# Two transformer blocks: attention, ReLU-squared MLP, gated embedding, convolution, recurrence

A Trainium2 kernel in Tile, and a series of changes to it. Each change is traced through the code, then its result is given.

The kernel streams every weight matrix through one list, `subs`. `emit_dma` loads two k-tiles into a `raw` tile up to `LOOK_DMA - 1` steps ahead, `emit_split` cuts them into a high part `whi` and a low part `wlo`, and `emit_mm` forms three matmuls per product into a two-bank `acc` tile. Norms, attention heads and transposes are generators in the lanes `a`, `c` and `b`, which `tick` advances one step at a time after each product step, with `credit` limiting `c`, `b` and the queued vector operations `vops`. A unit marked `tail` keeps its last weight tiles in `held`, so that the first half of its output is evacuated before the second half's matmuls end. Semaphores are generated from the order in which the code writes and reads tiles, while `need` and the keys in `S` keep a read from being emitted before its write.

## The inputs

The reference program's inputs, by name, type and shape:

~~~text
x: float32 [1, 256, 2048]
p: float32 [1, 1, 256, 256]
pre_mix_norm: float32 [1, 2048]
w_in: float32 [1, 2048, 4608]
q_norm: float32 [1, 128]
k_norm: float32 [1, 128]
rel_pos_bias: float32 [1, 8, 15, 31]
w_o: float32 [1, 2048, 2048]
post_mix_norm: float32 [1, 2048]
pre_mlp_norm: float32 [1, 2048]
w_up: float32 [1, 2048, 8192]
w_down: float32 [1, 8192, 2048]
post_mlp_norm: float32 [1, 2048]
pre_ple_norm: float32 [1, 2048]
w_ple_gate: float32 [1, 2048, 2048]
w_ple_proj: float32 [1, 256, 2048]
post_ple_norm: float32 [1, 2048]
c_2: float32 [1, 2048]
ctx_2: float32 [1, 256, 2048]
c_ctx_2: float32 [2048]
w_mod_2: float32 [1, 2048, 12288]
b_mod_2: float32 [1, 12288]
norm_pre_mix_2: float32 [1, 2048]
norm_post_mix_2: float32 [1, 2048]
norm_pre_mlp_2: float32 [1, 2048]
norm_post_mlp_2: float32 [1, 2048]
w_in_2: float32 [1, 2048, 11264]
conv_dw_w_2: float32 [1, 31, 1024]
conv_dw_b_2: float32 [1, 1024]
conv_ln_g_2: float32 [1, 1024]
conv_ln_b_2: float32 [1, 1024]
conv_pw_w_2: float32 [1, 1024, 2048]
hgrn_lb_logits_2: float32 [2, 2, 1024]
hgrn_norm_g_2: float32 [1, 1024]
hgrn_out_w_2: float32 [1, 1024, 2048]
w_out_2: float32 [1, 2048, 2048]
mlp_w1_2: float32 [1, 2048, 8192]
mlp_w2_2: float32 [1, 8192, 2048]
~~~

## The kernel

This version passes the check below. Parts that the changes do not touch are left out, as marked.

~~~python
import math
from collections import deque
from contextlib import ExitStack
import numpy as np
import concourse.bacc as bacc
import concourse.bass as bass
import concourse.tile as tile
from concourse import bass_utils, mybir
from concourse._compat import with_exitstack
F32 = mybir.dt.float32
F32R = mybir.dt.float32r
U8 = mybir.dt.uint8
AF = mybir.ActivationFunctionType
ALU = mybir.AluOpType
AX = mybir.AxisListType
P = 128
T = 256
D = 2048
KT = D // P
FF = 8192
NB = 512
HD = 128
EPS = 1e-6
SCALE = 1.0 / math.sqrt(HD)
NEG = -1.0e30
GRID_W = 64
CONV_W = 31
LOOK_DMA = 7
LOOK_SPLIT = 3
CREDIT = 1.4
VEC_A = 16
VEC_M = 102
VEC_C = 14
COLS = {}
def _col_layout():
    off = 0
    for name, n in (
        ("pre_mix_norm", 16), ("pre_mlp_norm", 16), ("pre_ple_norm", 16),
        ("norm_pre_mix_2", 16), ("norm_pre_mlp_2", 16), ("norm_post_mix_2", 16), ("norm_post_mlp_2", 16), ("c_2", 16), ("c_ctx_2", 16),
        ("b_mod_2", 96), ("conv_dw_b_2", 8), ("conv_ln_g_2", 8), ("conv_ln_b_2", 8),
        ("hgrn_norm_g_2", 8), ("hgrn_lb_logits_2", 32), ("conv_dw_w_2", 8 * CONV_W),
# ... lines 42 to 45 left out
NCOLS = _col_layout()
class Lhs:
    def __init__(self):
        self.parts, self.ready = {}, set()
    def put(self, k0, hi, lo):
        for i in range(hi.shape[1]):
            self.parts[k0 + i] = (hi[:, i], lo[:, i])
    def __getitem__(self, kt):
        return self.parts[kt]
class Unit:
    def __init__(self, mode, w, lhs, evac=None, kts=None, first=True, last=True, ps=None, pre=None,
                 half=None, tail=False):
        self.mode, self.w, self.lhs, self.evac = mode, w, lhs, evac
# ... lines 59 to 62 left out
def tile_two_blocks(ctx: ExitStack, tc: tile.TileContext, a: dict):
    nc = tc.nc
    PS = bass.MemoryType.PSUM
    pool = lambda n, b, **kw: ctx.enter_context(tc.tile_pool(name=n, bufs=b, **kw))
# ... lines 67 to 82 left out
    def nm(s):
        cnt[0] += 1
        return f"{s}_{cnt[0]}"
    def slot(dt=F32):
        return big.tile([P, 4096], dt, tag="big", name=nm("big"))
    def slot8(dt=F32):
        return mid.tile([P, 2048], dt, tag="mid", name=nm("mid"))
    def t4(dt=F32):
        return tmp.tile([P, 1024], dt, tag="tmp", name=nm("tmp"))
    def t2():
        return t2p.tile([P, 512], F32, tag="t2", name=nm("t2"))
    def st(n):
        return stp.tile([P, 16], F32, tag="st", name=nm("st"))[:, 0:n]
    def bank():
        return msp.tile([P, 512], F32, tag="ms", name=nm("ms"))
    def lhs16(lhs):
        h, l = slot(F32R), slot(F32R)
        lhs.put(0, h.rearrange("p (k t) -> p k t", t=T), l.rearrange("p (k t) -> p k t", t=T))
        return lhs
    def lhs_pair(lhs, k0, t):
        s = t.rearrange("p (a k t) -> p a k t", a=2, t=T)
        lhs.put(k0, s[:, 0], s[:, 1])
        return s[:, 0], s[:, 1]
    def stt(out, in0, scalar, in1, op0=ALU.mult, op1=ALU.add):
        dve.scalar_tensor_tensor(out, in0, scalar, in1, op0=op0, op1=op1)
    def tt(out, in0, in1, op):
        dve.tensor_tensor(out=out, in0=in0, in1=in1, op=op)
    def ts(out, in0, s1, s2=None, op0=ALU.mult, op1=None):
        if op1 is None:
            dve.tensor_scalar(out, in0, s1, None, op0=op0)
        else:
            dve.tensor_scalar(out, in0, s1, s2, op0=op0, op1=op1)
    def actf(out, in_, func, **kw):
        act.activation(out=out, in_=in_, func=func, **kw)
    def f32(ap):
        return ap.bitcast(F32)
    cols = cp.tile([P, NCOLS], F32, name="cols")
    ident = cp.tile([P, P], F32, name="ident")
    ones = cp.tile([P, P], F32, name="ones")
    hmask = cp.tile([P, 14, 64], U8, name="hmask")
    nhalf = cp.tile([P, 1], F32, name="nhalf")
    modc = cp.tile([P, 128], F32, name="modc")
    silc = cp.tile([P, 32], F32, name="silc")
    lbt = cp.tile([P, 32], F32, name="lbt")
    sblk = cp.tile([P, 64], F32, name="sblk")
    def col(name, i=None):
        o, n = COLS[name]
        return cols[:, o:o + n] if i is None else cols[:, o + i:o + i + 1]
    lanes = {"a": deque(), "b": deque(), "c": deque()}
    credit = [0.0]
    def run_lane(k):
        q = lanes[k]
        if not q:
            return False
        try:
            credit[0] -= next(q[0]) or 0.0
        except StopIteration:
            q.popleft()
            return run_lane(k)
        return True
    def tick():
        credit[0] = max(min(credit[0] + CREDIT, CREDIT), -1.5)
        run_lane("a")
        for k in ("c", "b"):
            if credit[0] > 0:
                run_lane(k)
        n = 3 if len(vops) > 6 else 2
        while vops and n and (credit[0] > 0 or len(vops) > 4):
            vops.popleft()()
            credit[0] -= 0.67
            n -= 1
    def flush(ks="acb"):
        while any(run_lane(k) for k in ks):
            pass
    def need(lhs, kt):
        while kt not in lhs.ready:
            assert any(run_lane(k) for k in "acb"), "operand never made"
    def rms_pow(out, ss, n):
        tmpv = st(out.shape[1])
        ts(tmpv, ss, 1.0 / n, EPS, ALU.mult, ALU.add)
        pool_e.tensor_tensor(out=out, in0=tmpv, in1=nhalf.to_broadcast([P, out.shape[1]]), op=ALU.pow)
    def split_into(lhs, kt, src):
        hi, lo = lhs[kt]
        actf(hi, src, AF.Copy)
        tt(lo, src, f32(hi), ALU.subtract)
    def tr_block(src, b, lhs, s1, b1=None):
        for pr in range(2):
            pb = bank().rearrange("p (j t) -> p j t", j=2)
            for j in range(2):
                kt = 4 * b + 2 * pr + j
                for h in range(2):
                    pe.transpose(pb[:, j, h * P:(h + 1) * P], src[:, h, kt * P:(kt + 1) * P], ident)
            for j in range(2):
                kt = 4 * b + 2 * pr + j
                hi, lo = lhs[kt]
                if b1 is None:
                    actf(hi, pb[:, j], AF.Copy, scale=s1[:, kt:kt + 1])
                    stt(lo, pb[:, j], s1[:, kt:kt + 1], f32(hi), ALU.mult, ALU.subtract)
                else:
                    actf(hi, pb[:, j], AF.Identity, scale=s1[:, kt:kt + 1], bias=b1[:, kt:kt + 1])
                    y = t2()[:, 0:T]
                    if j == 0:
                        ts(y, pb[:, j], s1[:, kt:kt + 1], b1[:, kt:kt + 1], ALU.mult, ALU.add)
                    else:
                        actf(y, pb[:, j], AF.Identity, scale=s1[:, kt:kt + 1], bias=b1[:, kt:kt + 1])
                    tt(lo, y, f32(hi), ALU.subtract)
                lhs.ready.add(kt)
    nsl = lambda w, c0: w[:, c0:c0 + NB]
    subs = []
    def add(u):
        for i in range(0, len(u.kts), 2):
            subs.append((u, i, min(2, len(u.kts) - i)))
    raws, his, los = {}, {}, {}
    def emit_dma(i):
        u, k0, n = subs[i]
        raw = rawp.tile([P, 2, NB], F32, tag="raw", name=nm("raw"))
        r0 = u.kts[k0] * P
        nc.sync.dma_start(out=raw[:, 0:n], in_=u.w[r0:r0 + n * P, :].rearrange("(k p) n -> p k n", p=P))
        raws[i] = raw
    def emit_split(i):
        u, k0, n = subs[i]
        raw = raws.pop(i)
        hi = hip.tile([P, 2, NB], F32R, tag="whi", name=nm("whi"))
        lo = lop.tile([P, 2, NB], F32R, tag="wlo", name=nm("wlo"))
        actf(hi[:, 0:n], raw[:, 0:n], AF.Copy)
        tt(lo[:, 0:n], raw[:, 0:n], f32(hi[:, 0:n]), ALU.subtract)
        his[i], los[i] = hi, lo
    def emit_vec(i):
        u, k0, n = subs[i]
        u.evac(u, raws.pop(i), k0, n)
    def emit_mm(i):
        u, k0, n = subs[i]
        if k0 == 0:
            if u.pre is not None:
                u.pre()
            if u.first:
                u.ps["t"] = accp.tile([P, 1024], F32, tag="acc", name=nm("acc"))
        ps = u.ps["t"]
        held.append((his.pop(i), los.pop(i), [u.kts[k0 + j] for j in range(n)]))
        done = k0 + n == len(u.kts)
        tail = u.tail and k0 + 4 >= len(u.kts)
        if u.mode == "nat":
            for s in range(2):
                if s == 0:
                    nat_mm(u, ps, held[-1:], s)
                elif not tail:
                    nat_mm(u, ps, held, s)
                elif done:
                    u.half(ps, 0)
                    nat_mm(u, ps, held, s)
        else:
            hi, lo, kts = held[0]
            for j, kt in enumerate(kts):
                need(u.lhs, kt)
                xh, xl = u.lhs[kt]
                first, last = u.first and kt == u.kts[0], u.last and kt == u.kts[-1]
                for b in range(4):
                    o = ps[:, b * T:(b + 1) * T]
                    sl = slice(b * P, (b + 1) * P)
                    pe.matmul(o, lhsT=hi[:, j, sl], rhs=xh, start=first and b % 2 == 0, stop=False)
                    pe.matmul(o, lhsT=hi[:, j, sl], rhs=xl, start=False, stop=False)
                    pe.matmul(o, lhsT=lo[:, j, sl], rhs=xh, start=False, stop=last and b % 2 == 1)
        if not tail or done:
            held.clear()
        if done:
            credit[0] -= 1.2
            if u.half is not None:
                if not tail:
                    u.half(ps, 0)
                u.half(ps, 1)
            elif u.evac is not None:
                u.evac(ps)
    held = []
    def nat_mm(u, ps, parts, s):
        o = ps[:, s * NB:(s + 1) * NB]
        sl = slice(s * P, (s + 1) * P)
        for hi, lo, kts in parts:
            for j, kt in enumerate(kts):
                need(u.lhs, kt)
                xh, xl = u.lhs[kt]
                first, last = u.first and kt == u.kts[0], u.last and kt == u.kts[-1]
                pe.matmul(o, lhsT=xh[:, sl], rhs=hi[:, j], start=first, stop=False)
                pe.matmul(o, lhsT=xh[:, sl], rhs=lo[:, j], start=False, stop=False)
                pe.matmul(o, lhsT=xl[:, sl], rhs=hi[:, j], start=False, stop=last)
    rows = lambda ap: ap.rearrange("(s p) d -> p s d", p=P)
    H = {"x": slot().rearrange("p (s d) -> p s d", s=2), "dram": a["x"][0]}
    h, xin = H["x"], rows(a["x"][0])
    def spill():
        H["dram"] = drp.tile([T, D], F32, name=nm("xs"))
        pool_e.dma_start(out=rows(H["dram"]), in_=H["x"])
    def reload():
        H["x"] = slot().rearrange("p (s d) -> p s d", s=2)
        pool_e.dma_start(out=H["x"], in_=rows(H["dram"]))
    nc.sync.dma_start(out=ident, in_=a["ident"])
    nc.scalar.dma_start(out=cols, in_=a["cols"])
    def load_x(b):
        nc.sync.dma_start(out=h[:, :, b * NB:(b + 1) * NB], in_=xin[:, :, b * NB:(b + 1) * NB])
    dve.memset(ones, 1.0)
    dve.memset(nhalf, -0.5)
    lhs_in = lhs16(Lhs())
    def rowtile(dst, src, n):
        pool_e.dma_start(out=dst, in_=src.rearrange("(o n) -> o n", o=1).to_broadcast([P, n]))
    rstd0 = cp.tile([P, 2], F32, name="rstd0")
    rstd1 = cp.tile([P, 2], F32, name="rstd1")
    att = slot()
    qaT = att[:, 0:2048].rearrange("p (h t) -> p h t", h=8)
    kaT = att[:, 2048:2560].rearrange("p (h t) -> p h t", h=2)
    va = att[:, 2560:3072].rearrange("p (s c) -> p s c", s=2)
    tabs = att[:, 3072:4096].rearrange("p (k s d) -> p k s d", k=4, s=2)
    def start_task():
        ss = st(8)
        for b in range(4):
            tr_block(h, b, lhs_in, col("pre_mix_norm"))
            yield 0.0
        for b in range(4):
            for s in range(2):
                actf(t2(), h[:, s, b * NB:(b + 1) * NB], AF.Square, accum_out=ss[:, s * 4 + b:s * 4 + b + 1])
            if b == 1:
                yield 0.0
        s2 = st(2)
        dve.tensor_reduce(out=s2, in_=ss.rearrange("p (s b) -> p s b", s=2), axis=AX.X, op=ALU.add)
        rms_pow(rstd0, s2, D)
        yield 0.0
    def prep_task():
        for _ in range(8):
            yield 0.0
        silu_c()
        yield 0.1
        lg = col("hgrn_lb_logits_2").rearrange("p (d l h) -> p d l h", d=2, l=2)
        mx, e0, e1 = st(16), st(16), st(16)
        v = lambda x: x.rearrange("p (d h) -> p d h", d=2)
        tt(v(mx), lg[:, :, 0], lg[:, :, 1], ALU.max)
        tt(v(e0), lg[:, :, 0], v(mx), ALU.subtract)
        tt(v(e1), lg[:, :, 1], v(mx), ALU.subtract)
        actf(e0, e0, AF.Exp)
        actf(e1, e1, AF.Exp)
        tt(e1, e1, e0, ALU.add)
        dve.reciprocal(out=e1, in_=e1)
        tt(lbt[:, 0:16], e0, e1, ALU.mult)
        ts(lbt[:, 16:32], lbt[:, 0:16], -1.0, 1.0, ALU.mult, ALU.add)
        yield 0.6
        hm = t4()[:, 0:896].rearrange("p (l t) -> p l t", l=14)
        pool_e.dma_start(out=hm, in_=a["hmask"])
        for _ in range(4):
            yield 0.0
        dve.tensor_copy(hmask, hm)
        yield 1.0
        cs = t2().rearrange("p (k s d) -> p k s d", k=2, s=2)
        pool_e.dma_start(out=cs, in_=a["rope"])
        gq = t2()
        pool_e.dma_start(out=gq, in_=a["qkn"].rearrange("(o k) d -> o (k d)", o=1).to_broadcast([P, 512]))
        gq = gq.rearrange("p (k o d) -> p k o d", k=4, o=1)
        for _ in range(4):
            yield 0.0
        for k in range(4):
            tt(tabs[:, k], cs[:, k % 2], gq[:, k].to_broadcast([P, 2, HD]), ALU.mult)
        S["tabs"] = True
        yield 1.5
    lanes["a"].append(start_task())
    lanes["b"].append(prep_task())
    mixT = lhs16(Lhs())
    def ev_scaled(dst, ps, rstd):
        for s in range(2):
            actf(dst[:, s], ps[:, s * NB:(s + 1) * NB], AF.Copy, scale=rstd[:, s:s + 1])
    def norm_rope_task(nat, c0, nh, tab, dstT, key):
        x = nat[:, :, c0:c0 + nh * HD].rearrange("p s (h d) -> p s h d", d=HD)
        rot = t4().rearrange("p (s c) -> p s c", s=2)[:, :, 0:nh * HD].rearrange("p s (h d) -> p s h d", d=HD)
        tt(rot, x, x, ALU.mult)
        ss, rs = st(2 * nh), st(2 * nh)
        dve.tensor_reduce(out=ss.rearrange("p (s h) -> p s h", s=2), in_=rot, axis=AX.X, op=ALU.add)
        rms_pow(rs, ss, HD)
        yield 2.4
        rsb = rs.rearrange("p (s h o) -> p s h o", s=2, o=1)
        while "tabs" not in S:
            yield 0.0
        for s in range(2):
            tt(x[:, s], x[:, s], rsb[:, s].to_broadcast([P, nh, HD]), ALU.mult)
        yield 1.2
        cg, sg = tabs[:, tab], tabs[:, tab + 1]
        for s in range(2):
            xv = x[:, s].rearrange("p h (r i d) -> p h r i d", r=2, i=2)
            rv = rot[:, s].rearrange("p h (r i d) -> p h r i d", r=2, i=2)
            sv = sg[:, s].rearrange("p (o r i d) -> p o r i d", o=1, r=2, i=2)
            for i in range(2):
                tt(rv[:, :, :, i], xv[:, :, :, 1 - i], sv[:, :, :, i].to_broadcast([P, nh, 2, 32]), ALU.mult)
        yield 1.4
        for s in range(2):
            tt(x[:, s], x[:, s], cg[:, s:s + 1].to_broadcast([P, nh, HD]), ALU.mult)
            tt(x[:, s], x[:, s], rot[:, s], ALU.add)
        yield 2.4
        yield from tr_heads(nat, c0, nh, dstT, key)
    def tr_heads(nat, c0, nh, dstT, key):
        yield 0.0
        for p0 in range(0, nh, 2):
            pb = bank().rearrange("p (j t) -> p j t", j=2)
            for j in range(2):
                for s in range(2):
                    c = c0 + (p0 + j) * HD
                    pe.transpose(pb[:, j, s * P:(s + 1) * P], nat[:, s, c:c + HD], ident)
            actf(dstT[:, p0:p0 + 2], pb, AF.Copy)
            if p0 + 2 >= nh:
                S[key] = True
            yield 0.0
    def heads_task(hs, keys):
        n = len(hs)
        pt, ptT = {}, {}
        while any(k not in S for k in keys):
            yield 0.0
        for i in range(n + 2):
            if i >= 2:
                kt, _, _, v, _ = hs[i - 2]
                po = bank()[:, 0:T]
                w = ptT.pop(i - 2)
                for ks in range(2):
                    pe.matmul(po, lhsT=v[:, ks], rhs=w[:, ks], start=ks == 0, stop=ks == 1)
                split_into(mixT, kt, po)
                mixT.ready.add(kt)
            if 1 <= i <= n:
                w = pt.pop(i - 1)
                pb = bank().rearrange("p (k t) -> p k t", k=2)
                for ks in range(2):
                    for s in range(2):
                        pe.transpose(pb[:, ks, s * P:(s + 1) * P], w[:, s, ks * P:(ks + 1) * P], ident)
                wT = t2().rearrange("p (k t) -> p k t", k=2)
                actf(wT, pb, AF.Copy)
                ptT[i - 1] = wT
            if i < n:
                kt, qT, kT, v, bias = hs[i]
                pb = bank().rearrange("p (s k) -> p s k", s=2)
                for s in range(2):
                    pe.matmul(pb[:, s], lhsT=qT[:, s * P:(s + 1) * P], rhs=kT, start=True, stop=True)
                w = t2().rearrange("p (s k) -> p s k", s=2)
                src, sc = pb, SCALE
                if bias is not None:
                    row = lambda z: z.rearrange("p s (r c) -> p (s r) c", c=GRID_W)
                    stt(row(w), row(pb), SCALE, row(bias)[:, :, ::-1], ALU.mult, ALU.add)
                    src, sc = w, 1.0
                mx, sm = st(2), st(2)
                dve.tensor_reduce(out=mx, in_=src, axis=AX.X, op=ALU.max)
                ts(mx, mx, -sc)
                for s in range(2):
                    actf(w[:, s], src[:, s], AF.Exp, scale=sc, bias=mx[:, s:s + 1], accum_out=sm[:, s:s + 1])
                dve.reciprocal(out=sm, in_=sm)
                for s in range(2):
                    ts(w[:, s], w[:, s], sm[:, s:s + 1])
                pt[i] = w
            yield 1.5 if bias is None else 2.1
        S["heads", hs[0][0]] = True
    nats = {}
    def ev_qa(u):
        def f(ps):
            nat = t4().rearrange("p (s c) -> p s c", s=2)
            ev_scaled(nat, ps, rstd0)
            lanes["c"].append(norm_rope_task(nat, 0, 4, 0, qaT[:, 4 * u:4 * u + 4], ("q", u)))
        return f
    def ev_kva(ps):
        nat = t4().rearrange("p (s c) -> p s c", s=2)
        ev_scaled(nat, ps, rstd0)
        dve.tensor_copy(va, nat[:, :, 256:512])
        lanes["c"].append(norm_rope_task(nat, 0, 2, 2, kaT, "ka"))
        lanes["b"].append(heads_task([(i, qaT[:, i], kaT[:, i // 4], va[:, :, (i // 4) * HD:(i // 4 + 1) * HD], None)
                                      for i in range(8)], [("q", 0), ("q", 1), "ka"]))
    grp = {}
    def ev_b(g, which):
        def f(ps):
            if which == 0:
                while g == 1 and ("heads", 0) not in S:
                    assert run_lane("c") or run_lane("b")
                s = slot()
                grp[g] = dict(q=s[:, 0:1024].rearrange("p (h t) -> p h t", h=4),
                              k=s[:, 1024:2048].rearrange("p (h t) -> p h t", h=4),
                              v=s[:, 2048:3072].rearrange("p (s c) -> p s c", s=2),
                              m=s[:, 3072:3584].rearrange("p (s k) -> p s k", s=2))
                b8 = slot8()
                grp[g]["b"] = b8.rearrange("p (h s k) -> p h s k", h=4, s=2)
                t = a["bias_flip"]
                bv = b8.rearrange("p (h s r c) -> p h s r c", h=4, s=2, r=4)
                for hh in range(4):
                    for s in range(2):
                        for rl in range(2):
                            src = bass.AP(t.tensor, t.offset + (4 * g + hh) * 465 + (7 - 2 * s - rl) * 31 + 15 - 63,
                                          [[1, 64], [31, 4], [1, 64]])
                            pool_e.dma_start(out=bv[rl * 64:rl * 64 + 64, hh, s], in_=src)
                pool_e.dma_start(out=grp[g]["m"], in_=a["wmask"])
            gd = grp[g]
            if which == 2:
                ev_scaled(gd["v"], ps, rstd0)
                for hh in range(4):
                    tt(gd["b"][:, hh], gd["b"][:, hh], gd["m"], ALU.add)
                lanes["b"].append(heads_task([(8 + 4 * g + i, gd["q"][:, i], gd["k"][:, i],
                                               gd["v"][:, :, i * HD:(i + 1) * HD], gd["b"][:, i]) for i in range(4)],
                                             [(g, 0), (g, 1)]))
                return
            nat = t4().rearrange("p (s c) -> p s c", s=2)
            ev_scaled(nat, ps, rstd0)
            lanes["c"].append(tr_heads(nat, 0, 4, gd["q" if which == 0 else "k"], (g, which)))
        return f
    w_o = a["w_o"][0]
    S = {}
    def new_mix():
        S["mix"] = slot().rearrange("p (s d) -> p s d", s=2)
        S["ss"] = st(8)
    def sq_gain(nb, s, src, after):
        actf(t2(), src, AF.Square, accum_out=S["ss"][:, s * 4 + nb:s * 4 + nb + 1])
        tt(S["blk"][nb][:, s], src, S["gain", nb], ALU.mult)
        if after is not None:
            after(s)
    def set_blocks(mix, last=None):
        S["blk"] = [mix[:, :, nb * NB:(nb + 1) * NB] for nb in range(4)]
        if last is not None:
            S["blk"][3] = last
    def ev_mix(nb, after=None):
        def f(ps, s):
            if nb == 0 and s == 0:
                new_mix()
                set_blocks(S["mix"])
            sq_gain(nb, s, ps[:, s * NB:(s + 1) * NB], after)
        return f
    def resid_rs(s, scale=None):
        s1, rs = st(1), st(1)
        dve.tensor_reduce(out=s1, in_=S["ss"][:, s * 4:s * 4 + 4], axis=AX.X, op=ALU.add)
# ... lines 504 to 511 left out
        return rs
    def upd(rs, b, s, dst=None):
        x = H["x"][:, s, b * NB:(b + 1) * NB]
        stt(x if dst is None else dst, S["blk"][b][:, s], rs, x, ALU.mult, ALU.add)
    def after_resid(lhs, gcol, rstd_out, scale=None):
        def f(s):
            rs = resid_rs(s, scale)
            if s == 0:
                for b in range(4):
                    upd(rs, b, s)
            else:
                lhs16(lhs)
                upd(rs, 0, s)
                upd(rs, 1, s)
                lanes["a"].append(task(rs))
        def task(rs):
            x, mix = H["x"], S["mix"]
            for _ in range(2):
                yield 0.0
            for b in range(4):
                tr_block(x, b, lhs, gcol)
                if b < 2:
                    upd(rs, b + 2, 1)
                yield 0.0
            ss = st(2)
            for s in range(2):
                actf(mix[:, s], x[:, s], AF.Square, accum_out=ss[:, s:s + 1])
            rms_pow(rstd_out, ss, D)
            spill()
            yield 0.0
        return f
    def after_mod(lhs, sc0, sh0, dst, gname, ahead=None, lane="a"):
        ss, rs2 = st(8), st(2)
        def sums(s, b):
            sl = slice(b * NB, (b + 1) * NB)
            actf(t2(), H["x"][:, s, sl], AF.Square, accum_out=ss[:, s * 4 + b:s * 4 + b + 1])
        def rstd(s):
            s1 = st(1)
            dve.tensor_reduce(out=s1, in_=ss[:, s * 4:s * 4 + 4], axis=AX.X, op=ALU.add)
            rms_pow(rs2[:, s:s + 1], s1, D)
        def scale(s, b):
            sl = slice(b * NB, (b + 1) * NB)
            ts(S["mix"][:, s, sl], H["x"][:, s, sl], rs2[:, s:s + 1])
        def f(s):
            if s == 0 and ahead is not None:
                ahead()
            rs = resid_rs(s)
            if s == 0:
                for b in range(4):
                    upd(rs, b, s)
            else:
                lhs16(lhs)
                lanes[lane].append(task(rs))
        def task(rs):
            for b in range(4):
                sums(0, b)
            for b in range(4):
                upd(rs, b, 1)
                sums(1, b)
                if b % 2 == 1:
                    yield 1.4
            rstd(0)
            mk_scale(dst, sc0, gname)
            for b in range(4):
                scale(0, b)
            rstd(1)
            scale(1, 0)
            yield 2.2
            for b in range(4):
                if b < 3:
                    scale(1, b + 1)
                tr_block(S["mix"], b, lhs, dst, modc[:, sh0:sh0 + 16])
                yield 2.4
            spill()
            yield 0.0
        return f
    def load_row(src, nb):
        t = t2()
        rowtile(t, src[nb * NB:(nb + 1) * NB], NB)
        S["gain", nb] = t
    u_lhs = Lhs()
    psA, psB = {}, {}
    def mlp(w_up, w_dn, lhs, pre_last, after):
        chunks = {}
        dl = [Lhs() for _ in range(4)]
        def ev_up(c, u):
            def f(ps):
                if u == 0:
                    chunks[c] = lhs_pair(dl[c // 2], 8 * (c % 2), slot(F32R))
                hi, lo = (z[:, 4 * u:4 * u + 4] for z in chunks[c])
                r = t4()
                actf(r, ps, AF.Relu)
                actf(r, r, AF.Square)
                rv = r.rearrange("p (k t) -> p k t", t=T)
                actf(hi, rv, AF.Copy)
                tt(lo, rv, f32(hi), ALU.subtract)
                k0 = 8 * (c % 2) + 4 * u
                dl[c // 2].ready.update(range(k0, k0 + 4))
            return f
        def ev_dn(d, nb):
            def f(ps):
                if d == 0 and nb == 0:
                    new_mix()
                pv = ps.rearrange("p (s c) -> p s c", s=2)
                dst = S["mix"][:, :, nb * NB:(nb + 1) * NB]
                if d == 0:
                    actf(dst, pv, AF.Copy)
                else:
                    tt(dst, dst, pv, ALU.add)
            return f
        def ev_last(nb):
            def f(ps, s):
                if nb == 3 and s == 0:
                    set_blocks(S["mix"], t4().rearrange("p (s c) -> p s c", s=2))
                elif nb == 0 and s == 0:
                    set_blocks(S["mix"])
                dst = S["mix"][:, s, nb * NB:(nb + 1) * NB]
                tt(dst, dst, ps[:, s * NB:(s + 1) * NB], ALU.add)
                sq_gain(nb, s, dst, after if nb == 3 else None)
            return f
        def up(c):
            return [Unit("T", nsl(w_up, c * 1024 + u * NB), lhs, ev_up(c, u))
                    for u in range(2)]
        def down(d):
            wd = w_dn[d * 2048:(d + 1) * 2048, :]
            if d < 3:
                return [Unit("nat", nsl(wd, nb * NB), dl[d], ev_dn(d, nb)) for nb in range(4)]
            return [Unit("nat", nsl(wd, nb * NB), dl[d], pre=pre_last(nb), half=ev_last(nb), tail=nb == 3)
                    for nb in range(4)]
        units = up(0) + up(1) + up(2) + down(0) + up(3) + up(4) + down(1) + up(5) + up(6) + down(2) + up(7) + down(3)
        return units
    vec_units = []
    vops = deque()
    def ev_vec(blk, with_ctx, st_):
        def f(u, raw, k0, n):
            def op(j, kt, c):
                def g():
                    if kt == 0 and c == 0:
                        st_["acc"] = vap.tile([P, 1024], F32, tag="vacc", name=nm("vacc")).rearrange(
                            "p (c n) -> p c n", c=2)
                    acc = st_["acc"][:, c]
                    sc = silc[:, c * 16 + kt:c * 16 + kt + 1]
                    if kt == 0:
                        ts(acc, raw[:, j], sc)
                    else:
                        stt(acc, raw[:, j], sc, acc, ALU.mult, ALU.add)
                    if kt == 15 and c == int(with_ctx):
                        lanes["a"].append(finish_vec(blk, with_ctx, st_["acc"]))
                return g
            for j in range(n):
                for c in range(2 if with_ctx else 1):
                    vops.append(op(j, u.kts[k0 + j], c))
        return f
    def finish_vec(blk, with_ctx, acc):
# ... lines 666 to 675 left out
        for c in range(2 if with_ctx else 1):
            dst = {0: 0, 1: 16, 2: 96, 3: 64, 4: 80, 5: 112}[sec] + (32 if c else 0) + nb * 4
            tt(modc[:, dst:dst + 4], pb[:, c * 4:c * 4 + 4], cols[:, o:o + 4], ALU.add)
            if sec in (2, 5):
                g = col("norm_post_mix_2" if sec == 2 else "norm_post_mlp_2")[:, nb * 4:nb * 4 + 4]
                tt(modc[:, dst:dst + 4], modc[:, dst:dst + 4], g, ALU.mult)
    def gate_row_task(c0, nb):
        dg = t2()
        for j in range(4):
# ... lines 685 to 699 left out
    vec_all = [x for blk in [*range(8), *range(12, 20), *range(8, 12), *range(20, 24)] for x in vec_subs[blk]]
    def add_mixed(units, n):
        steps = [(u, i, min(2, len(u.kts) - i)) for u in units for i in range(0, len(u.kts), 2)]
        done = 0
        for k, step in enumerate(steps):
            subs.append(step)
            while done < n * (k + 1) // len(steps):
                subs.append(vec_all.pop(0))
                done += 1
    def silu_c():
        cc = cols[:, COLS["c_2"][0]:COLS["c_2"][0] + 32]
        actf(silc, cc, AF.Sigmoid)
        tt(silc, silc, cc, ALU.mult)
# ... lines 713 to 731 left out
    rstd2 = cp.tile([P, 2], F32, name="rstd2")
    def before_ple(nb):
        def f():
            load_row(a["post_mlp_norm"][0], nb)
            if nb == 0:
                reload()
                lanes["b"].append(p_task())
        return f
    def before_gate(nb):
        def f():
            load_row(a["post_ple_norm"][0], nb)
            if nb == 0:
                lanes["b"].append(ctx_task())
        return f
    g_lhs = Lhs()
    mlp1 = mlp(a["w_up"][0], a["w_down"][0], u_lhs, before_ple,
               after_resid(g_lhs, col("pre_ple_norm"), rstd2, rstd1))
    for u in mlp1[:3]:
        add(u)
    add_mixed(mlp1[3:], VEC_M)
    p_lhs = Lhs()
    E = {}
    def p_task():
        pn = t2().rearrange("p (s c) -> p s c", s=2)
        pool_e.dma_start(out=pn, in_=a["p"][0, 0].rearrange("(s p) c -> p s c", p=P))
        for _ in range(5):
            yield 0.0
        pl = t4(F32R).rearrange("p (a k t) -> p a k t", a=2, k=2)
        p_lhs.put(0, pl[:, 0], pl[:, 1])
        pb = bank().rearrange("p (k t) -> p k t", k=2)
        for k in range(2):
            for s in range(2):
                pe.transpose(pb[:, k, s * P:(s + 1) * P], pn[:, s, k * P:(k + 1) * P], ident)
            split_into(p_lhs, k, pb[:, k])
        p_lhs.ready.update((0, 1))
        yield 0.7
    def ev_proj(nb):
        def f(ps):
            if nb == 0:
                E["e"] = slot().rearrange("p (s d) -> p s d", s=2)
            actf(E["e"][:, :, nb * NB:(nb + 1) * NB], ps.rearrange("p (s c) -> p s c", s=2), AF.Copy)
        return f
    def ev_gate(nb):
        def f(ps, s):
            if s == 0:
                E["s"] = t4().rearrange("p (s c) -> p s c", s=2)
                if nb == 0:
                    S["mix"] = E["e"]
                    S["ss"] = st(8)
                    set_blocks(S["mix"])
                elif nb == 3:
                    set_blocks(S["mix"], E["s"])
            sg = E["s"][:, s]
            actf(sg, ps[:, s * NB:(s + 1) * NB], AF.Sigmoid, scale=rstd2[:, s:s + 1])
            dst = S["mix"][:, s, nb * NB:(nb + 1) * NB]
            tt(dst, dst, sg, ALU.mult)
            sq_gain(nb, s, dst, after_gate if nb == 3 else None)
# ... lines 789 to 798 left out
    s_m, s_c, s_f = sblk[:, 0:16], sblk[:, 16:32], sblk[:, 32:48]
    def mk_scale(dst, sc0, gname):
        stt(dst, modc[:, sc0:sc0 + 16], 1.0, col(gname), ALU.add, ALU.mult)
    def norm_mod_task(src, xn, lhs, s1, b1):
        ss, rs = st(8), st(2)
        for b in range(4):
# ... lines 805 to 835 left out
    C = {}
    def lb_col(d, hd):
        return lbt[:, d * 8 + hd:d * 8 + hd + 1], lbt[:, 16 + d * 8 + hd:16 + d * 8 + hd + 1]
# ... lines 839 to 844 left out
    def ctx_state_task(g, d, f):
# ... lines 846 to 873 left out
        if "t" not in S0:
            S0["t"] = slot8().rearrange("p (d h c) -> p d h c", d=2, h=8)
        actf(S0["t"][:, d, 4 * g:4 * g + 4], pb.rearrange("p (h c) -> p h c", h=4), AF.Copy)
        yield 0.0
    def ev_ctx(g, which):
        def f(ps):
            if which == 0:
                C[g] = t4().rearrange("p (s c) -> p s c", s=2)
                actf(C[g], ps.rearrange("p (s c) -> p s c", s=2), AF.Copy)
                return
            ft = t4()
            forget(ft, ps, which - 1, g)
            lanes["b"].append(ctx_state_task(g, which - 1, ft))
        return f
    ctx_units = [Unit("nat" if k == 0 else "T", nsl(w2, 1024 * k + NB * g), c_lhs, ev_ctx(g, k))
                 for g in range(2) for k in range(3)]
    def ctx_first():
        while "ctx" not in S:
            assert run_lane("b")
    after_gate = after_mod(x_lhs, 16, 0, s_m, "norm_pre_mix_2", ctx_first, "b")
    add_mixed(ctx_units, VEC_C)
    u_T = Lhs()
    V = {}
    def cwt(b, j):
        o = COLS["conv_dw_w_2"][0] + b * CONV_W + j
        return cols[:, o:o + 1]
    def ev_cg(g):
        def f(ps):
            V["sig"] = t4()
            actf(V["sig"], ps, AF.Sigmoid)
        return f
    def ev_cv(g):
        def f(ps):
            if g == 0:
                s = slot()
                V["pad"] = s[:, 0:1504].rearrange("p (b r c) -> p b r c", b=4, r=4)
                V["co"] = s[:, 2048:4096].rearrange("p (b t) -> p b t", b=8)
                pool_e.memset(s[:, 0:1504], 0.0)
                tt(s[:, 0:1504].rearrange("p (r c) -> p r c", c=94)[:, :, 15:79],
                   ps.rearrange("p (r c) -> p r c", c=64), V["sig"].rearrange("p (r c) -> p r c", c=64), ALU.mult)
                lanes["c"].append(conv_h_task())
            else:
                V["uv"] = t4().rearrange("p (b t) -> p b t", b=4)
                tt(V["uv"], ps.rearrange("p (b t) -> p b t", b=4), V["sig"].rearrange("p (b t) -> p b t", b=4), ALU.mult)
                lanes["c"].append(conv_v_task())
# ... lines 919 to 989 left out
    R = {}
    def ev_hg(g, which):
        def f(ps):
            if which == "i":
                r = slot().rearrange("p (k c) -> p k c", k=4)
                R[g] = dict(f=r[:, 0:2], q=r[:, 2], v=r[:, 3].rearrange("p (s c) -> p s c", s=2))
                actf(R[g]["v"], ps.rearrange("p (s c) -> p s c", s=2), AF.Copy)
            elif which == "f":
                forget(R[g]["f"][:, 0], ps, 0, g)
            elif which == "b":
                forget(R[g]["f"][:, 1], ps, 1, g)
            elif which == "g":
                gs = t4()
                actf(gs, ps, AF.Sigmoid)
                tt(gs, gs, ps, ALU.mult)
                R[g]["g"] = gs.rearrange("p (s h c) -> p s h c", s=2, h=4)
            else:
                sg = t4()
                actf(sg, ps, AF.Sigmoid)
                stt(R[g]["q"], ps, HD ** -0.5, sg, ALU.mult, ALU.mult)
                lanes["b"].append(hgrn_task(g))
        return f
    def hgrn_task(g):
# ... lines 1013 to 1045 left out
        while m < 128:
            nb_ = 64 // m
            pss = []
            for d in range(2):
                pb = bank()
                pbv = pb.rearrange("p (s h t) -> p s h t", s=2, h=4)
                K_, Q_ = (Kf, Qf) if d == 0 else (Kb, Qb)
# ... lines 1053 to 1082 left out
        for d in range(2):
            pb = bank().rearrange("p (h t) -> p h t", h=4)
            K_, Q_ = (Kf, Qf) if d == 0 else (Kb, Qb)
# ... lines 1086 to 1129 left out
    def hg_units(g):
        return [Unit("nat" if k in "ig" else "T", nsl(w2, col0[k] + NB * g), x_lhs, ev_hg(g, k)) for k in "ifbgq"]
    def conv_units(g):
        return [Unit("T", nsl(w2, 6144 + NB * g), x_lhs, ev_cg(g)), Unit("T", nsl(w2, 5120 + NB * g), x_lhs, ev_cv(g))]
    b2 += conv_units(0) + conv_units(1) + hg_units(0) + hg_units(1)
    y_T = Lhs()
    M = {}
    def ev_sig(ps):
        M["sig"] = t4()
        actf(M["sig"], ps, AF.Sigmoid)
    def ev_pw(nb):
        def f(ps):
            if nb == 0:
                M["y"] = slot().rearrange("p (n c) -> p n c", n=4)
            tt(M["y"][:, nb], M["sig"], ps, ALU.mult)
        return f
    def ev_ho(nb):
        def f(ps):
            if nb == 0:
                M["T"] = [slot(F32R).rearrange("p (k t) -> p k t", t=T) for _ in range(2)]
                y_T.put(0, *M["T"])
            y = M["y"][:, nb]
            tt(M["sig"], M["sig"], ps, ALU.mult)
            tt(y, y, M["sig"], ALU.add)
            yv = y.rearrange("p (k t) -> p k t", t=T)
            hi, lo = (z[:, 4 * nb:4 * nb + 4] for z in M["T"])
            actf(hi, yv, AF.Copy)
            tt(lo, yv, f32(hi), ALU.subtract)
            y_T.ready.update(range(4 * nb, 4 * nb + 4))
# ... lines 1159 to 1169 left out
        def f():
            lanes["a"].append(gate_row_task(96, nb))
            if nb == 0:
                reload()
# ... lines 1174 to 1182 left out
        def f():
            lanes["a"].append(gate_row_task(112, nb))
            if nb == 0:
                reload()
# ... lines 1187 to 1202 left out
    for i, sub in enumerate(subs):
        while loaded < min(i + LOOK_DMA, len(subs)):
            if loaded < 8 and loaded % 2 == 0:
                load_x(loaded // 2)
            emit_dma(loaded)
            loaded += 1
        if sub[0].mode == "vec":
            emit_vec(i)
            continue
        k = prods.index(i)
        if k == 0:
            run_lane("a")
            emit_split(prods[0])
            split = 1
            run_lane("a")
        u = sub[0]
        if k and subs[prods[k - 1]][0].tail and not subs[prods[k - 1]][0] is u:
            need(u.lhs, u.kts[0])
        look = LOOK_SPLIT - int(u.tail and sub[1] + sub[2] == len(u.kts))
        while split < min(k + min(look, k + 1) + 1, len(prods)):
            emit_split(prods[split])
            split += 1
        emit_mm(i)
        tick()
    flush()
def _consts():
    n_freq = 32
    t = np.arange(T)
    freqs = (np.float32(10000.0) ** (-np.arange(n_freq, dtype=np.float32) / np.float32(n_freq))).astype(np.float32)
    tab = np.zeros((P, 2, 2, HD), np.float32)
    for rc, pos in enumerate((t // GRID_W, t % GRID_W)):
        ang = (pos.astype(np.float32)[:, None] * freqs[None, :]).astype(np.float32)
# ... lines 1235 to 1256 left out
_DIRECT = (
# ... lines 1258 to 1278 left out
def build(nc, arrs):
    aps = {}
    for n, v in arrs.items():
        aps[n] = nc.dram_tensor(n, v.shape, mybir.dt.from_np(v.dtype), kind="ExternalInput").ap()
    aps["out"] = nc.dram_tensor("out", (1, T, D), F32, kind="ExternalOutput").ap()
    with tile.TileContext(nc) as tc:
        tile_two_blocks(tc, aps)
def kernel(**inputs):
    arrs = _layout(inputs)
    nc = bacc.Bacc("TRN2", target_bir_lowering=False, num_devices=1)
    build(nc, arrs)
    res = bass_utils.run_bass_kernel_spmd(nc, [arrs], core_ids=[0])
    return res.results[0]["out"]
~~~

## The check

Each version is built for the chip and then run in the instruction-level simulator with its race detector on. The run must end, and the outputs must be finite and agree with the reference within bounds. A version can fail by a data race (a PSUM bank conflict among them), a semaphore race, a deadlock, NaN or inf, wrong values, a read of memory that it has not written, or a refusal by the build. The simulator fills memory that was never written with NaN and refuses most reads of bytes that still belong to an earlier tile. Tile gives a tile its slot at its first write; tiles of one tag take their slots in the order in which the code first writes them, while other ready work may be reordered; a deadlock over slots is found when the kernel is built.

## Change 1, to the kernel above

~~~diff
--- before.py
+++ after.py
@@ -25,9 +25,11 @@
 NEG = -1.0e30
 GRID_W = 64
 CONV_W = 31
-LOOK_DMA = 7
+LOOK_DMA = 6
 LOOK_SPLIT = 3
 CREDIT = 1.4
+TAIL = 3
+WARM = 6
 VEC_A = 16
 VEC_M = 102
 VEC_C = 14
@@ -120,6 +122,7 @@
     ident = cp.tile([P, P], F32, name="ident")
     ones = cp.tile([P, P], F32, name="ones")
     hmask = cp.tile([P, 14, 64], U8, name="hmask")
+    gain0 = cp.tile([P, 16], F32, name="gain0")
     nhalf = cp.tile([P, 1], F32, name="nhalf")
     modc = cp.tile([P, 128], F32, name="modc")
     silc = cp.tile([P, 32], F32, name="silc")
@@ -166,27 +169,29 @@
         actf(hi, src, AF.Copy)
         tt(lo, src, f32(hi), ALU.subtract)
     def tr_block(src, b, lhs, s1, b1=None):
-        for pr in range(2):
-            pb = bank().rearrange("p (j t) -> p j t", j=2)
-            for j in range(2):
-                kt = 4 * b + 2 * pr + j
-                for h in range(2):
-                    pe.transpose(pb[:, j, h * P:(h + 1) * P], src[:, h, kt * P:(kt + 1) * P], ident)
-            for j in range(2):
-                kt = 4 * b + 2 * pr + j
-                hi, lo = lhs[kt]
-                if b1 is None:
-                    actf(hi, pb[:, j], AF.Copy, scale=s1[:, kt:kt + 1])
-                    stt(lo, pb[:, j], s1[:, kt:kt + 1], f32(hi), ALU.mult, ALU.subtract)
+        for pr in range(2 * b, 2 * b + 2):
+            tr_pair(src, pr, lhs, s1, b1)
+    def tr_pair(src, pr, lhs, s1, b1=None):
+        pb = bank().rearrange("p (j t) -> p j t", j=2)
+        for j in range(2):
+            kt = 2 * pr + j
+            for h in range(2):
+                pe.transpose(pb[:, j, h * P:(h + 1) * P], src[:, h, kt * P:(kt + 1) * P], ident)
+        for j in range(2):
+            kt = 2 * pr + j
+            hi, lo = lhs[kt]
+            if b1 is None:
+                actf(hi, pb[:, j], AF.Copy, scale=s1[:, kt:kt + 1])
+                stt(lo, pb[:, j], s1[:, kt:kt + 1], f32(hi), ALU.mult, ALU.subtract)
+            else:
+                actf(hi, pb[:, j], AF.Identity, scale=s1[:, kt:kt + 1], bias=b1[:, kt:kt + 1])
+                y = t2()[:, 0:T]
+                if j == 0:
+                    ts(y, pb[:, j], s1[:, kt:kt + 1], b1[:, kt:kt + 1], ALU.mult, ALU.add)
                 else:
-                    actf(hi, pb[:, j], AF.Identity, scale=s1[:, kt:kt + 1], bias=b1[:, kt:kt + 1])
-                    y = t2()[:, 0:T]
-                    if j == 0:
-                        ts(y, pb[:, j], s1[:, kt:kt + 1], b1[:, kt:kt + 1], ALU.mult, ALU.add)
-                    else:
-                        actf(y, pb[:, j], AF.Identity, scale=s1[:, kt:kt + 1], bias=b1[:, kt:kt + 1])
-                    tt(lo, y, f32(hi), ALU.subtract)
-                lhs.ready.add(kt)
+                    actf(y, pb[:, j], AF.Identity, scale=s1[:, kt:kt + 1], bias=b1[:, kt:kt + 1])
+                tt(lo, y, f32(hi), ALU.subtract)
+            lhs.ready.add(kt)
     nsl = lambda w, c0: w[:, c0:c0 + NB]
     subs = []
     def add(u):
@@ -220,7 +225,7 @@
         ps = u.ps["t"]
         held.append((his.pop(i), los.pop(i), [u.kts[k0 + j] for j in range(n)]))
         done = k0 + n == len(u.kts)
-        tail = u.tail and k0 + 4 >= len(u.kts)
+        tail = u.tail and k0 + 2 * TAIL >= len(u.kts)
         if u.mode == "nat":
             for s in range(2):
                 if s == 0:
@@ -273,11 +278,15 @@
     def reload():
         H["x"] = slot().rearrange("p (s d) -> p s d", s=2)
         pool_e.dma_start(out=H["x"], in_=rows(H["dram"]))
-    nc.sync.dma_start(out=ident, in_=a["ident"])
-    nc.scalar.dma_start(out=cols, in_=a["cols"])
     def load_x(b):
-        nc.sync.dma_start(out=h[:, :, b * NB:(b + 1) * NB], in_=xin[:, :, b * NB:(b + 1) * NB])
+        sl = slice(b * T, (b + 1) * T)
+        nc.sync.dma_start(out=h[:, :, sl], in_=xin[:, :, sl])
+    nc.scalar.dma_start(out=ident, in_=a["ident"])
+    nc.scalar.dma_start(out=gain0, in_=a["cols"][:, 0:16])
     dve.memset(ones, 1.0)
+    warm = bank()
+    for i in range(WARM):
+        pe.matmul(warm[:, 0:P], lhsT=ones, rhs=ones, start=True, stop=True)
     dve.memset(nhalf, -0.5)
     lhs_in = lhs16(Lhs())
     def rowtile(dst, src, n):
@@ -291,20 +300,24 @@
     tabs = att[:, 3072:4096].rearrange("p (k s d) -> p k s d", k=4, s=2)
     def start_task():
         ss = st(8)
-        for b in range(4):
-            tr_block(h, b, lhs_in, col("pre_mix_norm"))
-            yield 0.0
-        for b in range(4):
+        def squares(b):
             for s in range(2):
                 actf(t2(), h[:, s, b * NB:(b + 1) * NB], AF.Square, accum_out=ss[:, s * 4 + b:s * 4 + b + 1])
-            if b == 1:
-                yield 0.0
+        for pr in range(8):
+            tr_pair(h, pr, lhs_in, gain0)
+            if pr == 3:
+                nc.scalar.dma_start(out=cols, in_=a["cols"])
+            if pr > 2 and pr % 2 == 1:
+                squares(pr // 2 - 1)
+            yield 0.0
+        squares(3)
         s2 = st(2)
         dve.tensor_reduce(out=s2, in_=ss.rearrange("p (s b) -> p s b", s=2), axis=AX.X, op=ALU.add)
         rms_pow(rstd0, s2, D)
+        S["rstd0"] = True
         yield 0.0
     def prep_task():
-        for _ in range(8):
+        for _ in range(14):
             yield 0.0
         silu_c()
         yield 0.1
@@ -342,6 +355,8 @@
     lanes["b"].append(prep_task())
     mixT = lhs16(Lhs())
     def ev_scaled(dst, ps, rstd):
+        while "rstd0" not in S:
+            assert run_lane("a")
         for s in range(2):
             actf(dst[:, s], ps[:, s * NB:(s + 1) * NB], AF.Copy, scale=rstd[:, s:s + 1])
     def norm_rope_task(nat, c0, nh, tab, dstT, key):
~~~

The change loads `x` in narrower column slices, emits the opening transposes pair by pair with gains from `gain0`, defers `cols`, adds warm-up matmuls, makes `ev_scaled` wait for `rstd0`, and resizes `LOOK_DMA` and the tail. Two things are to be checked: whether the `load_x` calls write every column of `h` that `start_task` reads, and whether `hip` and `lop` have slots for the tiles `held` keeps under `TAIL`.

`load_x(b)` now covers `slice(b * T, (b + 1) * T)`, 256 columns. The main loop still calls it only under `loaded < 8 and loaded % 2 == 0`, so b takes 0 to 3 and columns 0 to 1023 of `h` are written. `tr_pair` with `pr` from 4 to 7 reads the other 1024 unwritten. That is a real fault, but it shows only when the kernel runs; slots are settled earlier, at the build.

`k0 + 2 * TAIL >= len(u.kts)` holds steps 10, 12 and 14, where steps 12 and 14 were held before. Then step 12 had four live `whi` tiles (12, 14 and two of the next unit), and the `- int(...)` in `look` kept step 14 at four as well, which points to a pool of four slots. Now step 12 adds tile 10, which makes five.

The fifth tile's `actf` in `emit_split` waits for a slot. Tile 10 frees one only after its `s == 1` matmuls, which the code emits at step 14, behind that write. Unsplit `raw` tiles then keep their slots, the weight DMAs stop too, and the build deadlocks.

Verdict: it deadlocks.

Result: the version deadlocked.

~~~text
DeadlockException: Deadlock detected!
Tile whi_547_2865 (needed by I-2867, InstActivation from kernel.py::118) is waiting for a slot of tag 'whi' of pool 'hip' (bufs=4); all of that tag's slots are held by whi_534_2793, whi_537_2811, whi_541_2831, whi_544_2851.
Tile raw_571_3004 (needed by I-3005, InstDMACopy from kernel.py::205) is waiting for a slot of tag 'raw' of pool 'rawp' (bufs=6); all of that tag's slots are held by raw_539_2827, raw_543_2849, raw_546_2863, raw_549_2875, raw_560_2927, raw_561_2929.
If the tiles on a line above must be live at the same time, raise bufs= for their tag or give some of them another tag.
  line 1304, in kernel: build(nc, arrs)
  line 1299, in build: with tile.TileContext(nc) as tc:
~~~

## Change 2, to the kernel above

~~~diff
--- before.py
+++ after.py
@@ -181,10 +181,7 @@
                 else:
                     actf(hi, pb[:, j], AF.Identity, scale=s1[:, kt:kt + 1], bias=b1[:, kt:kt + 1])
                     y = t2()[:, 0:T]
-                    if j == 0:
-                        ts(y, pb[:, j], s1[:, kt:kt + 1], b1[:, kt:kt + 1], ALU.mult, ALU.add)
-                    else:
-                        actf(y, pb[:, j], AF.Identity, scale=s1[:, kt:kt + 1], bias=b1[:, kt:kt + 1])
+                    ts(y, pb[:, j], s1[:, kt:kt + 1], b1[:, kt:kt + 1], ALU.mult, ALU.add)
                     tt(lo, y, f32(hi), ALU.subtract)
                 lhs.ready.add(kt)
     nsl = lambda w, c0: w[:, c0:c0 + NB]
@@ -245,7 +242,6 @@
         if not tail or done:
             held.clear()
         if done:
-            credit[0] -= 1.2
             if u.half is not None:
                 if not tail:
                     u.half(ps, 0)
~~~

The change computes `y` in `tr_block` with `ts` for both values of `j`, and stops subtracting 1.2 from `credit` when a unit finishes. Two things are to be checked: whether `y` holds the scaled and shifted `pb` values for both halves before `lo` is formed, and whether the lane steps and `vops` that `tick` now emits first write their tiles in an order that lets every slot be released.

For each `j`, two transposes fill the 256 columns of `pb[:, j]`. `ts(y, pb[:, j], ..., ALU.mult, ALU.add)` multiplies by the gain column and adds the shift column, the same formula as the `AF.Identity` call with `scale` and `bias`. It has one tensor input from PSUM, the most that the Trainium skill's PSUM page allows a VectorE instruction. `tt(lo, y, f32(hi), ALU.subtract)` follows and reads `y`, so a dependency orders it, and `lo` is taken against the `hi` actually stored.

`credit` gates only lanes `c`, `b` and the `vops`; lane `a` runs in every tick. Without the debit the tick after a unit's last step sees up to 1.2 more, still capped at `CREDIT`, and still runs one step per lane. Lane order, `need` and the `S` keys stay.

Tiles such as `nat` and `rot` or the heads' `w` and `wT`, which live across a `yield`, are last read in a later step of the same task. More credit brings that step nearer, so fewer tiles of the tag are written by later units in between. A `vops` entry popped sooner frees its `raw` tile sooner.

Verdict: it passes the check.

Result: the version passed the check.

## Change 3, on top of change 2

~~~diff
--- before.py
+++ after.py
@@ -886,7 +886,7 @@
     def ctx_first():
         while "ctx" not in S:
             assert run_lane("b")
-    after_gate = after_mod(x_lhs, 16, 0, s_m, "norm_pre_mix_2", ctx_first, "b")
+    after_gate = after_mod(x_lhs, 16, 0, s_m, "norm_pre_mix_2", ctx_first)
     add_mixed(ctx_units, VEC_C)
     u_T = Lhs()
     V = {}
@@ -1212,8 +1212,6 @@
             split = 1
             run_lane("a")
         u = sub[0]
-        if k and subs[prods[k - 1]][0].tail and not subs[prods[k - 1]][0] is u:
-            need(u.lhs, u.kts[0])
         look = LOOK_SPLIT - int(u.tail and sub[1] + sub[2] == len(u.kts))
         while split < min(k + min(look, k + 1) + 1, len(prods)):
             emit_split(prods[split])
~~~

The change queues the `after_gate` task on lane `a` instead of `b`, and drops the `need` call made ahead of the splits for the unit following a tail unit. Two things are to be checked: whether the task's reads of `S["blk"][3]` are emitted before later `t4` tiles need that slot, and whether the `modc` columns that `mk_scale` reads are written by then.

`tick` calls `run_lane("a")` first and without looking at `credit`, while lane `b` also needs `credit[0] > 0`. The task is queued in `u.half(ps, 1)`, and `upd(rs, 3, 1)`, the last read of `S["blk"][3]`, is in its second step. The weight stream's next `t4`, `C[g]` in `ev_ctx`, comes only at the end of an eight-step unit. The read is therefore emitted ahead of it.

`mk_scale` reads `modc` columns 16 to 31, and `tr_block` takes its bias from columns 0 to 15. `vec_all` puts blocks 0 to 7 first; at two of 16 k-tiles per step they need 64 steps, and `VEC_M` alone places 102 inside `mlp1`. The `vops` queue is first in, first out, and drains whenever it exceeds four, so their `finish_vec` tasks enter lane `a` before this task and finish first.

The dropped `need` leaves the one in `emit_mm`, which precedes every matmul on its operand. With `held` cleared, steps k to k+3 keep four `whi` tiles live, the same number as inside a unit.

Verdict: it passes the check.

Result: the version passed the check.

## Change 4, to the kernel above

~~~diff
--- before.py
+++ after.py
@@ -581,7 +581,7 @@
                 if b < 3:
                     scale(1, b + 1)
                 tr_block(S["mix"], b, lhs, dst, modc[:, sh0:sh0 + 16])
-                yield 2.4
+                yield 0.0
             spill()
             yield 0.0
         return f
@@ -746,9 +746,7 @@
     g_lhs = Lhs()
     mlp1 = mlp(a["w_up"][0], a["w_down"][0], u_lhs, before_ple,
                after_resid(g_lhs, col("pre_ple_norm"), rstd2, rstd1))
-    for u in mlp1[:3]:
-        add(u)
-    add_mixed(mlp1[3:], VEC_M)
+    add_mixed(mlp1, VEC_M)
     p_lhs = Lhs()
     E = {}
     def p_task():
~~~

The change makes the transpose steps of the `after_mod` task yield 0.0 instead of 2.4, and spreads the `VEC_M` vector steps over all units of `mlp1`, including the first three. Two things are to be checked: whether `vops` releases each `raw` tile before a later `emit_dma` needs its slot, and whether the work `tick` emits between those transposes leaves `bank` and `t2` slots that can be released.

`emit_vec` queues two or four `vops` per `raw` tile, and these are its last readers. `mlp1` has 32 units of eight steps, so `add_mixed` now spreads 102 vector steps over 256 product steps instead of 232. `n * (k + 1) // len(steps)` then puts them two or three product steps apart.

`tick` pops while `credit[0] > 0 or len(vops) > 4`, so above four entries it pops whatever the credit is. A step that finds four entries raises them to at most eight; one tick takes three, leaving five, and the next returns to four before another vector step arrives. The old spacing, also two or three, had the same peak of eight, so no more `raw` tiles wait than before.

Within `tr_block`, each `bank` tile is written by four transposes and read by the activations and vector operations, and each `y` is read by `tt`, all before control returns to the task's `yield`. At the changed `yield 0.0` the task holds no `bank` or `t2` tile. Steps and `vops` emitted there find those slots releasable, and the held `rs2` is finished with in no more ticks than before.

Verdict: it passes the check.

Result: the version passed the check.

## Change 5, on top of change 3

~~~diff
--- before.py
+++ after.py
@@ -141,7 +141,7 @@
             return run_lane(k)
         return True
     def tick():
-        credit[0] = max(min(credit[0] + CREDIT, CREDIT), -1.5)
+        credit[0] = min(credit[0] + CREDIT, CREDIT)
         run_lane("a")
         for k in ("c", "b"):
             if credit[0] > 0:
@@ -332,7 +332,6 @@
             yield 0.0
         for k in range(4):
             tt(tabs[:, k], cs[:, k % 2], gq[:, k].to_broadcast([P, 2, HD]), ALU.mult)
-        S["tabs"] = True
         yield 1.5
     lanes["a"].append(start_task())
     lanes["b"].append(prep_task())
@@ -340,7 +339,7 @@
     def ev_scaled(dst, ps, rstd):
         for s in range(2):
             actf(dst[:, s], ps[:, s * NB:(s + 1) * NB], AF.Copy, scale=rstd[:, s:s + 1])
-    def norm_rope_task(nat, c0, nh, tab, dstT, key):
+    def norm_rope_task(nat, c0, nh, tab, dstT):
         x = nat[:, :, c0:c0 + nh * HD].rearrange("p s (h d) -> p s h d", d=HD)
         rot = t4().rearrange("p (s c) -> p s c", s=2)[:, :, 0:nh * HD].rearrange("p s (h d) -> p s h d", d=HD)
         tt(rot, x, x, ALU.mult)
@@ -349,8 +348,6 @@
         rms_pow(rs, ss, HD)
         yield 2.4
         rsb = rs.rearrange("p (s h o) -> p s h o", s=2, o=1)
-        while "tabs" not in S:
-            yield 0.0
         for s in range(2):
             tt(x[:, s], x[:, s], rsb[:, s].to_broadcast([P, nh, HD]), ALU.mult)
         yield 1.2
@@ -366,8 +363,8 @@
             tt(x[:, s], x[:, s], cg[:, s:s + 1].to_broadcast([P, nh, HD]), ALU.mult)
             tt(x[:, s], x[:, s], rot[:, s], ALU.add)
         yield 2.4
-        yield from tr_heads(nat, c0, nh, dstT, key)
-    def tr_heads(nat, c0, nh, dstT, key):
+        yield from tr_heads(nat, c0, nh, dstT)
+    def tr_heads(nat, c0, nh, dstT):
         yield 0.0
         for p0 in range(0, nh, 2):
             pb = bank().rearrange("p (j t) -> p j t", j=2)
@@ -376,14 +373,13 @@
                     c = c0 + (p0 + j) * HD
                     pe.transpose(pb[:, j, s * P:(s + 1) * P], nat[:, s, c:c + HD], ident)
             actf(dstT[:, p0:p0 + 2], pb, AF.Copy)
-            if p0 + 2 >= nh:
-                S[key] = True
-            yield 0.0
-    def heads_task(hs, keys):
+            yield 0.0
+    def heads_task(hs):
         n = len(hs)
         pt, ptT = {}, {}
-        while any(k not in S for k in keys):
-            yield 0.0
+        while lanes["c"]:
+            yield 0.0
+        yield 0.0
         for i in range(n + 2):
             if i >= 2:
                 kt, _, _, v, _ = hs[i - 2]
@@ -429,15 +425,15 @@
         def f(ps):
             nat = t4().rearrange("p (s c) -> p s c", s=2)
             ev_scaled(nat, ps, rstd0)
-            lanes["c"].append(norm_rope_task(nat, 0, 4, 0, qaT[:, 4 * u:4 * u + 4], ("q", u)))
+            lanes["c"].append(norm_rope_task(nat, 0, 4, 0, qaT[:, 4 * u:4 * u + 4]))
         return f
     def ev_kva(ps):
         nat = t4().rearrange("p (s c) -> p s c", s=2)
         ev_scaled(nat, ps, rstd0)
         dve.tensor_copy(va, nat[:, :, 256:512])
-        lanes["c"].append(norm_rope_task(nat, 0, 2, 2, kaT, "ka"))
+        lanes["c"].append(norm_rope_task(nat, 0, 2, 2, kaT))
         lanes["b"].append(heads_task([(i, qaT[:, i], kaT[:, i // 4], va[:, :, (i // 4) * HD:(i // 4 + 1) * HD], None)
-                                      for i in range(8)], [("q", 0), ("q", 1), "ka"]))
+                                      for i in range(8)]))
     grp = {}
     def ev_b(g, which):
         def f(ps):
@@ -466,12 +462,11 @@
                 for hh in range(4):
                     tt(gd["b"][:, hh], gd["b"][:, hh], gd["m"], ALU.add)
                 lanes["b"].append(heads_task([(8 + 4 * g + i, gd["q"][:, i], gd["k"][:, i],
-                                               gd["v"][:, :, i * HD:(i + 1) * HD], gd["b"][:, i]) for i in range(4)],
-                                             [(g, 0), (g, 1)]))
+                                               gd["v"][:, :, i * HD:(i + 1) * HD], gd["b"][:, i]) for i in range(4)]))
                 return
             nat = t4().rearrange("p (s c) -> p s c", s=2)
             ev_scaled(nat, ps, rstd0)
-            lanes["c"].append(tr_heads(nat, 0, 4, gd["q" if which == 0 else "k"], (g, which)))
+            lanes["c"].append(tr_heads(nat, 0, 4, gd["q" if which == 0 else "k"]))
         return f
     w_o = a["w_o"][0]
     S = {}
@@ -536,7 +531,7 @@
             spill()
             yield 0.0
         return f
-    def after_mod(lhs, sc0, sh0, dst, gname, ahead=None, lane="a"):
+    def after_mod(lhs, sc0, sh0, dst, gname, ahead=None):
         ss, rs2 = st(8), st(2)
         def sums(s, b):
             sl = slice(b * NB, (b + 1) * NB)
@@ -555,29 +550,28 @@
             if s == 0:
                 for b in range(4):
                     upd(rs, b, s)
+                    sums(s, b)
             else:
                 lhs16(lhs)
-                lanes[lane].append(task(rs))
+                lanes["a"].append(task(rs))
         def task(rs):
-            for b in range(4):
-                sums(0, b)
             for b in range(4):
                 upd(rs, b, 1)
                 sums(1, b)
-                if b % 2 == 1:
-                    yield 1.4
-            rstd(0)
+                if b == 0:
+                    rstd(0)
+                yield 0.0
             mk_scale(dst, sc0, gname)
+            rstd(1)
             for b in range(4):
                 scale(0, b)
-            rstd(1)
+            yield 0.0
             scale(1, 0)
-            yield 2.2
             for b in range(4):
                 if b < 3:
                     scale(1, b + 1)
                 tr_block(S["mix"], b, lhs, dst, modc[:, sh0:sh0 + 16])
-                yield 2.4
+                yield 0.0
             spill()
             yield 0.0
         return f
@@ -742,9 +736,7 @@
     g_lhs = Lhs()
     mlp1 = mlp(a["w_up"][0], a["w_down"][0], u_lhs, before_ple,
                after_resid(g_lhs, col("pre_ple_norm"), rstd2, rstd1))
-    for u in mlp1[:3]:
-        add(u)
-    add_mixed(mlp1[3:], VEC_M)
+    add_mixed(mlp1, VEC_M)
     p_lhs = Lhs()
     E = {}
     def p_task():
~~~

The change removes the credit floor, the `S["tabs"]` wait and the keys that `tr_heads` set, starts `heads_task` once lane `c` is empty, reorders `after_mod`, and mixes vector steps into all of `mlp1`. Two things are to be checked: whether `prep_task` writes `tabs` before any `norm_rope_task` reads it, and whether an empty `lanes["c"]` means that every operand of `heads_task` has been written.

`prep_task` writes `tabs` in its twentieth step: eight empty yields, two working steps, four yields around the `hm` load, the mask copy, four more yields, then the `tt` into `tabs[:, k]`. Lane `b` gets at most one step per `tick`, and `need` reaches it only when `a` and `c` have nothing to run. `norm_rope_task` reads `tabs` in its third step, through `sv`, and no line now makes it wait.

Take a rope unit opening the weight stream. Its 16 k-tiles are eight product steps, so its task enters lane `c` before the eighth tick, when `b` has had at most seven steps. From there `c` goes first in each tick, and `b` follows only if credit is left. The first two `c` steps cost 2.4 and 1.2, so `b` has at most nine steps when the third reads. The read is emitted before the write, and the bytes of `att` behind `tabs` are still unwritten.

`run_lane` drops a generator only at `StopIteration`, so an empty `lanes["c"]` does mean that every queued task has emitted its writes. `heads_task` also stands behind `prep_task` in lane `b`, so it starts after `tabs` is written and that place does not decide.

Verdict: it reads memory that it has not written, or goes out of bounds.

Result: the version read memory that it had not written, or went out of bounds.

~~~text
RuntimeError: Attempt to read data for sbuf tensor big_4_113 (id: 20) accessed memory that's uninitialized
~~~
